# A change to a kernel

A Trainium2 kernel in raw Bass. Each change is traced through the code before it is run; then its result is given, and at the end why.

## The inputs

From the reference program:

~~~python
D_MODEL = 1024
BATCH = 1
SEQ = 128
DEPTH = 2
DEC_BATCH = 1
DEC_SEQ = 512
PAST_LEN = 256
GRID_W = 64
N_EVEN = (DEPTH + 1) // 2
N_ODD = DEPTH // 2
N_MOD = 9
D_FF = 2816
EPS = 1e-6
ROPE_BASE = 10000.0
NEG = -1e30
MLA_HEADS = 8
MLA_NOPE = 64
MLA_ROPE = 32
MLA_QK = MLA_NOPE + MLA_ROPE
MLA_V = 64
MLA_Q_LORA = 256
MLA_KV_LORA = 128
M_HEADS = 4
M_DK = 64
M_DV = 128
M_CHUNK = 128
S_HEADS = 16
S_KV_HEADS = 4
S_GROUP = S_HEADS // S_KV_HEADS
S_HEAD_DIM = 64
S_WINDOW = 128
S_BLOCK = 128
DENSE_Q_BLOCK = 128
DENSE_SWEEP_KEYS = 2048
EVEN_SPLITS = (MLA_Q_LORA, MLA_KV_LORA, MLA_ROPE, M_HEADS * M_DK, M_HEADS * M_DK, M_HEADS * M_DV, M_HEADS * M_DV, 4 * M_HEADS)
EVEN_SPLIT_IDX = tuple(int(v) for v in np.cumsum(EVEN_SPLITS)[:-1])
EVEN_IN = sum(EVEN_SPLITS)
EVEN_MIX = MLA_HEADS * MLA_V + M_HEADS * M_DV
ODD_IN = (S_HEADS + 2 * S_KV_HEADS) * S_HEAD_DIM
ODD_MIX = S_HEADS * S_HEAD_DIM
kernel_name = 'hybrid_mla_mlstm_swa_flow_step'
~~~

The reference program's inputs, by name, type and shape:

~~~text
x_prompt: float32 [1, 128, 1024]
x_sample: float32 [1, 512, 1024]
cache_mla_ckv: float32 [1, 1, 256, 128]
cache_mla_krope: float32 [1, 1, 256, 32]
state_mlstm_C: float32 [1, 1, 2, 4, 64, 128]
state_mlstm_n: float32 [1, 1, 2, 4, 64]
state_mlstm_m: float32 [1, 1, 2, 4]
cache_swa_k: float32 [1, 1, 4, 256, 64]
cache_swa_v: float32 [1, 1, 4, 256, 64]
c: float32 [1, 1024]
c_ctx: float32 [1024]
ada_w: float32 [2, 1024, 9216]
ada_b: float32 [2, 9216]
norm_g: float32 [2, 6, 1024]
ffn_w_gate: float32 [2, 2, 1024, 2816]
ffn_w_up: float32 [2, 2, 1024, 2816]
ffn_w_down: float32 [2, 2, 2816, 1024]
even_w_in: float32 [1, 1024, 1968]
mla_g_qa: float32 [1, 256]
mla_g_kva: float32 [1, 128]
mla_w_qb: float32 [1, 256, 768]
mla_w_kvb: float32 [1, 128, 1024]
mlstm_gate_b: float32 [1, 16]
mlstm_g_out: float32 [1, 512]
even_w_out: float32 [1, 1024, 1024]
odd_w_in: float32 [1, 1024, 1536]
swa_sink: float32 [1, 16]
odd_w_out: float32 [1, 1024, 1024]
~~~

## The kernel

This version passes the check below. Parts that the changes do not touch are left out, as marked.

~~~python
from contextlib import ExitStack
import concourse.bass as bass
# ... lines 3 to 8 stand in the diff
P = 128
D = 1024
KT = D // P
CTX, LAT = 128, 512
T = CTX + LAT
TH = T // 2
PAST = 256
# ... lines 16 to 20 left out
MLA_HEADS, NOPE, ROPE, MLA_V, Q_LORA = 8, 64, 32, 64, 256
MLA_QK = NOPE + ROPE
M_HEADS, M_DK, M_DV = 4, 64, 128
CHUNKS = T // P
S_HEADS, KV_HEADS, HEAD = 16, 4, 64
KEYS = CTX + PAST + LAT
# ... lines 27 to 30 left out
def plan_stages():
# ... lines 32 to 38 left out
        order += [(f"gu{f}", FT, 8), (f"dn{f}", 8, 11)]
    for i, (name, blocks, tiles) in enumerate(order):
        stages[name] = dict(name=name, blocks=blocks, tiles=tiles, base=first,
# ... lines 42 to 56 stand in the diff
    with ExitStack() as ctx:
        def sb(name, shape, dt=F32):
            return ctx.enter_context(nc.sbuf_tensor(name, shape, dt))
        def sem(name):
            return ctx.enter_context(nc.semaphore(name))
        xT = sb("xT", [P, KT, T])
        w_raw = sb("w_raw", [P, 2, SLOT])
        w_hi = sb("w_hi", [P, 2, SLOT], F32R)
        w_lo = sb("w_lo", [P, 2, SLOT], F32R)
        ones = sb("ones", [P, P])
# ... lines 67 to 73 stand in the diff
        m_in = sb("m_in", [P, 8])
# ... lines 75 to 80 stand in the diff
                return scope.enter_context(nc.sbuf_tensor(name, shape, dt))
            cond = asb("cond", [P, KT, 2])
# ... lines 83 to 88 left out
        with ExitStack() as scope:
            def fsb(name, shape, dt=F32):
                return scope.enter_context(nc.sbuf_tensor(name, shape, dt))
            hx_hi = fsb("hx_hi", [P, KT, T], F32R)
            hx_lo = fsb("hx_lo", [P, KT, T], F32R)
# ... lines 94 to 102 left out
        with ExitStack() as scope:
            def esb(name, shape, dt=F32, s=scope):
                return s.enter_context(nc.sbuf_tensor(name, shape, dt))
# ... lines 106 to 112 left out
            with ExitStack() as even:
                pm = esb("pm", [P, 13, T], s=even)
# ... lines 115 to 129 stand in the diff
                    onehot = esb("onehot", [P, 8, P], s=ml)
                    rows3 = esb("rows3", [P, 3, T], s=ml)
                    acol = esb("acol", [P, CHUNKS, ROWS], s=ml)
# ... lines 133 to 141 left out
                    with ExitStack() as early:
                        rows = esb("rows", [P, 6, T], s=early)
                    hm = esb("hm", [P, M_HEADS, T], s=ml)
# ... lines 145 to 164 stand in the diff
        hi_done, lo_done, w_used = sem("hi_done"), sem("lo_done"), sem("w_used")
        act_chain, dve_chain, y_scaled = sem("act_chain"), sem("dve_chain"), sem("y_scaled")
        cond_act, cond_ready = sem("cond_act"), sem("cond_ready")
        row_ready, col_ready, mod_added, mods_ready = sem("row_ready"), sem("col_ready"), sem("mod_added"), sem("mods_ready")
        silu_done, mul_done, hhi_done, block_free = sem("silu_done"), sem("mul_done"), sem("hhi_done"), sem("block_free")
        sq_ready, ssq_done = sem("sq_ready"), sem("ssq_done")
        msq_ready, rstd_ready = sem("msq_ready"), sem("rstd_ready")
        x_ready, xsq_ready, xsq_used = sem("x_ready"), sem("xsq_ready"), sem("xsq_used")
        pre_ready, hxhi_ready, hx_ready = sem("pre_ready"), sem("hxhi_ready"), sem("hx_ready")
        out_stored = sem("out_stored")
        proj_done = sem("proj_done")
# ... lines 176 to 183 stand in the diff
        weigh_ready, gain_ready, state_ready = sem("weigh_ready"), sem("gain_ready"), sem("state_ready")
        numden_ready, head_done = sem("numden_ready"), sem("head_done")
        hm_sq, hm_sum, hm_rstd, hm_f, hm_hi, mix_ready = (sem("hm_sq"), sem("hm_sum"), sem("hm_rstd"), sem("hm_f"),
                                                         sem("hm_hi"), sem("mix_ready"))
        odd_swap, odd_rope = sem("odd_swap"), sem("odd_rope")
# ... lines 189 to 195 stand in the diff
            eng.wait_ge(chain, chained[chain.name])
        ada_w, ffn_gu, ffn_dn = io["ada_w"], io["ffn_gu"], io["ffn_dn"]
        def bank_pair(i):
            return ps[:, 2 * i:2 * i + 2, 0:TH]
        def halves(tile):
            return tile.rearrange("p (n t) -> p n t", n=2)
        def split_hi(act, c, slot, tiles, wait_used=True):
# ... lines 203 to 206 left out
        def split_lo(dve, c, slot, tiles, wait_used=True):
# ... lines 208 to 216 left out
        for layer in range(2):
# ... lines 218 to 233 left out
        def evacuated(i):
            a = sum(kind in BY_ACT for kind, _ in BUILD[:i])
            return a, i - a
# ... lines 237 to 416 stand in the diff
                    nc.tensor.matmul(ps[:, 4 + t % 4, :], swap_o[:], po[:, t, CTX:T], start=True,
                                     stop=True).then_inc(odd_swap, 1)
                for c in range(CHUNKS):
                    if c >= 4:
                        pe.wait_ge(odd_rope, 10 + c - 3)
# ... lines 422 to 426 left out
                pe.wait_ge(o_done, len(MLA_GROUPS) + len(SWA_GROUPS))
                return
            pe.wait_ge(lora_sq, 3)
            for j, (bank, first, last) in enumerate(((0, True, False), (0, False, True), (2, True, True))):
                for h in range(2):
# ... lines 432 to 439 stand in the diff
                if i >= 4:
                    a, d = evacuated(i - 3)
# ... lines 442 to 490 left out
            for i in range(2 * M_HEADS):
# ... lines 492 to 511 left out
                for c in range(CHUNKS):
                    cols = slice(c * P, (c + 1) * P)
# ... lines 514 to 528 left out
        def act_mixer(act, s):
            if s["layer"] == 1:
# ... lines 531 to 537 stand in the diff
            for j in range(3):
                nc.scalar.activation(y[:, j, :], pa[:, j, :], ACT.Square).then_inc(lora_sq, 1)
            act.wait_ge(lora_sum, 1)
            link(act, act_chain, nc.scalar.activation(halves(y[:, 3, :]), bank_pair(0), ACT.Ln, bias=eps_col[:, 0:1],
                                                      scale=1.0 / Q_LORA))
            link(act, act_chain, nc.scalar.activation(halves(y[:, 4, :]), bank_pair(1), ACT.Ln, bias=eps_col[:, 0:1],
                                                      scale=1.0 / P))
            nc.scalar.activation(y[:, 3:5, :], y[:, 3:5, :], ACT.Exp, scale=-0.5).then_inc(lora_rstd, 1)
            for i, (kind, h) in enumerate(BUILD):
# ... lines 547 to 549 left out
                pair = i % 4
                if kind in ("gi", "gf"):
                    j = int(kind == "gf")
                    ins = nc.scalar.copy(halves(tmp[0:ROWS, j, :]), ps[0:ROWS, 2 * pair:2 * pair + 2, 0:TH])
# ... lines 554 to 560 stand in the diff
            act.wait_ge(o_done, len(MLA_GROUPS))
            act.wait_ge(gate_rows, 1)
            link(act, act_chain, nc.scalar.activation(rows[0:ROWS, 5, :], rows[0:ROWS, 4, :], ACT.Abs))
            link(act, act_chain, nc.scalar.activation(rows[0:ROWS, 5, :], rows[0:ROWS, 5, :], ACT.Exp, scale=-1.0))
            nc.scalar.activation(rows[0:ROWS, 5, :], rows[0:ROWS, 5, :], ACT.Ln, bias=one_col[0:ROWS, 0:1]).then_inc(gate_act, 1)
            for c in range(CHUNKS):
                act.wait_ge(turn_ready, c + 1)
                pair = 2 * (c % 4)
# ... lines 569 to 583 left out
            for h in range(M_HEADS):
                act.wait_ge(hm_sum, h + 1)
                out = (decay, weigh, g_inter, floor_m)[h][:]
                link(act, act_chain, nc.scalar.activation(halves(out), bank_pair(h), ACT.Ln, bias=eps_col[:, 0:1],
                                                          scale=1.0 / M_DV))
                nc.scalar.activation(out, out, ACT.Exp, scale=-0.5).then_inc(hm_rstd, 1)
            for h in range(M_HEADS):
                act.wait_ge(hm_f, h + 1)
                nc.scalar.copy(hx_hi[:, 4 + h, :], hm[:, h, :]).then_inc(hm_hi, 1)
# ... lines 593 to 607 stand in the diff
                                               in1=y[:, 3, :], op0=ALU.mult, op1=ALU.mult).then_inc(lora_ready, 1)
            nc.vector.scalar_tensor_tensor(out=ckv_keys[:, 0:CTX], in0=pa[:, 2, 0:CTX], scalar=gains[:, 2:3],
# ... lines 610 to 616 stand in the diff
                link(dve, dve_chain, nc.vector.tensor_tensor(x, x, rope_e[rr, 0, :], ALU.mult))
                return nc.vector.tensor_tensor(x, x, y[rr, scratch, 0:LAT], ALU.add)
            for i, (kind, h) in enumerate(BUILD):
# ... lines 620 to 622 left out
                pair = i % 4
# ... lines 624 to 628 left out
                elif kind == "k":
                    ins = nc.vector.tensor_copy(kh[0:NOPE, h, :].rearrange("p (n t) -> p n t", n=2),
                                                ps[0:NOPE, 2 * pair:2 * pair + 2, 0:KEYS // 2])
# ... lines 632 to 637 stand in the diff
            B, A, M, G, F, SCR = range(6)
            nc.vector.tensor_scalar(rows[R, F, :], tmp[R, 1, :], row_bias[R, 1:2], None, ALU.add).then_inc(gate_rows, 1)
            link(dve, dve_chain, nc.vector.tensor_scalar(rows[R, A, :], tmp[R, 0, :], row_bias[R, 0:1], None, ALU.add))
# ... lines 641 to 649 left out
            def seen(row, d, c):
                if d == 0:
                    return rows[0:M_HEADS, row, c * P:(c + 1) * P], rows[0:M_HEADS, row, (c + 1) * P - 1:(c + 1) * P]
                part = rows[32:32 + M_HEADS, row, c * P:(c + 1) * P]
# ... lines 654 to 733 left out
            for h in range(M_HEADS):
# ... lines 735 to 738 left out
                nc.vector.tensor_tensor(hm[:, h, :], hm[:, h, :], pm[:, PM_O + h, :], ALU.mult).then_inc(hm_f, 1)
            for h in range(M_HEADS):
                dve.wait_ge(hm_hi, h + 1)
                nc.vector.tensor_tensor(hx_lo[:, 4 + h, :], hm[:, h, :], hx_hi[:, 4 + h, :].bitcast(F32),
                                        ALU.subtract).then_inc(mix_ready, 1)
        def sp_mixer_loads(sp, s):
# ... lines 745 to 762 stand in the diff
                sp.wait_ge(o_done, len(MLA_GROUPS))
                sp.dma_start(onehot[0:ROWS], io["onehot"]).then_inc(mix_loaded3, 16)
                sp.dma_start(state0[:], io["state0"]).then_inc(mix_loaded3, 16)
                sp.wait_ge(head_done, 8)
                sp.dma_start(io["out_state"], state_out[:]).then_inc(out_stored, 16)
                sp.dma_start(io["out_m"], m_in[0:ROWS, 6:7]).then_inc(out_stored, 16)
# ... lines 769 to 772 left out
        def _(sp):
# ... lines 774 to 815 left out
            for k in range(KT):
                sp.wait_ge(x_ready, KT * (len(SUBS) - 1) + k + 1)
                sp.dma_start(io["y"][:, k, :], xT[:, k, :]).then_inc(out_stored, 16)
            sp.wait_ge(out_stored, 16 * (KT + N_OUT))
# ... lines 820 to 825 stand in the diff
            nc.scalar.copy(cond_hl[:, :, 0:2], cond_silu[:]).then_inc(cond_act, 1)
            for q in range(2):
# ... lines 828 to 930 left out
        @block.vector
        def _(dve):
# ... lines 933 to 938 stand in the diff
                                    ALU.subtract).then_inc(cond_ready, 1)
            for q in range(2):
                split_lo(dve, q, q, 8, wait_used=False)
            def ada_group(g, par, last_tiles):
# ... lines 943 to 947 left out
                cols = ps[:, 2 + par, 0:8].rearrange("p (j c) -> p j c", c=2)
                nc.vector.tensor_tensor(mods[:, bass.ds(4 * g, 4), :], cols, ada_bias[:, bass.ds(4 * g, 4), :],
                                        ALU.add).then_inc(mod_added, 1)
            dve.wait_ge(in_loaded, CONSTS)
            with dve.Fori(0, 17) as i:
                for par in range(2):
                    ada_group(2 * i + par, par, 8)
# ... lines 955 to 961 stand in the diff
                        j = (layer * NMOD + 3 * sub + 1) * KT
                        last = nc.vector.scalar_tensor_tensor(out=mods[:, j:j + KT, ci], in0=mods[:, j:j + KT, ci],
# ... lines 964 to 966 left out
                        last = nc.vector.scalar_tensor_tensor(out=mods[:, j:j + KT, ci], in0=mods[:, j:j + KT, ci],
# ... lines 968 to 973 left out
            for si, s in enumerate(SUBS):
                n = si
                dve.wait_ge(rstd_ready, 2 * n + 1)
                def scaled(k):
                    if k >= 2:
                        dve.wait_ge(hx_ready, KT * n + k - 1)
                    for ci, (a, b) in enumerate(GROUPS):
                        last = nc.vector.scalar_tensor_tensor(out=tmp[:, k % 2, a:b], in0=xT[:, k, a:b],
# ... lines 982 to 1153 left out
                    pe.wait_ge(proj_done, 16 * s["layer"] + 2 * s["tiles_in"])
# ... lines 1155 to 1170 left out
def lay_out(inp):
# ... lines 1172 to 1260 left out
    w = f["odd_w_in"][0]
    wq = w[:, 0:D].reshape(D, S_HEADS, HEAD)[:, order].reshape(D, D)
# ... lines 1263 to 1269 stand in the diff
OUTS = {"y": (P, KT, T), "out_ckv": (P, CTX), "out_krope": (ROPE, CTX), "out_state": (P, 2, 2, 2 * P),
        "out_m": (ROWS, 1), "out_kv": (P, 4, CTX)}
# ... lines 1272 to 1280 left out
def kernel(**inputs):
# ... lines 1282 to 1285 left out
    io = {k[3:]: nc.dram_tensor(k, v.shape, mybir.dt.from_np(v.dtype), kind="ExternalInput").ap()
          for k, v in arrays.items()}
    for name, shape in OUTS.items():
        io[name] = nc.dram_tensor("res_" + name, shape, F32, kind="ExternalOutput").ap()
# ... lines 1290 to 1292 left out
~~~

## The check

Each version is built for the chip and then run in the instruction-level simulator with its race detector on. The run must end, and the outputs must be finite and agree with the reference within bounds. A version can fail by a data race, a semaphore race, a deadlock, NaN or inf, wrong values, a read of memory that it has not written, or a refusal by the build. The simulator fills memory that was never written with NaN and refuses most reads of bytes that still belong to an earlier tile.

## Change 1, to the kernel above

~~~diff
--- before.py
+++ after.py
@@ -3,6 +3,7 @@
 from concourse import mybir
 F32 = mybir.dt.float32
 F32R = mybir.dt.float32r
+BF16 = mybir.dt.bfloat16
 ACT = mybir.ActivationFunctionType
 ALU = mybir.AluOpType
 AX = mybir.AxisListType
@@ -42,15 +43,25 @@
                             next_tiles=order[i + 1][2] if i + 1 < len(order) else 0)
         first += 2 * blocks
     return stages
-def attention_plan():
-    mla, swa = [], []
-    for h in range(MLA_HEADS):
-        mla.append([("mla", h, -1, 0)])
-        mla.append([("mla", h, n, n) for n in range(LAT // P)])
-    for g in range(KV_HEADS):
-        for n in range(-1, LAT // P):
-            swa.append([("swa", g, n, i) for i in range(S_HEADS // KV_HEADS)])
-    return mla, swa
+def attention_plan(layer):
+    steps, g, u, b = [], 0, 0, 0
+    for lay in range(2):
+        out = []
+        for h in range((MLA_HEADS, KV_HEADS)[lay]):
+            for ns in (((-1, 0),), ((-1, 0), (1,), (2,), (3,)))[lay]:
+                step = []
+                for n in ns:
+                    if lay == 0:
+                        size, local, past = (1, (0, 1), 0) if n < 0 else (LAT // P, (0, (KEYS - CTX) // P), 0)
+                    else:
+                        size, past = S_HEADS // KV_HEADS, 0 if n < 0 else PAST // P
+                        local = (0, 1) if n < 0 else (max(n - 1, 0), min(n + 2, LAT // P))
+                    keys = local[1] - local[0] + past
+                    step.append(dict(g=g, u=u, b=b, h=h, n=n, size=size, local=local, keys=keys, r=64 * (h % 2)))
+                    g, u, b = g + 1, u + size, b + keys
+                out.append(step)
+        steps.append(out)
+    return steps[layer]
 def build(nc, io, upto=99):
     S = plan_stages()
     N_CHUNKS = max(s["base"] + 2 * s["blocks"] for s in S.values())
@@ -67,7 +78,8 @@
         eps_col = sb("eps_col", [P, 1])
         mods = sb("mods", [P, 2 * NMOD * KT, 2])
         rstd = sb("rstd", [P, T])
-        small = sb("small", [P, 64])
+        maxes = sb("maxes", [P, 4, 4])
+        sink_e = sb("sink_e", [P, 4, 4])
         neg_sink = sb("neg_sink", [P, 2 * S_HEADS])
         gains = sb("gains", [P, 8])
         row_bias = sb("row_bias", [P, 3])
@@ -75,6 +87,11 @@
         one_col = sb("one_col", [P, 1])
         ident = sb("ident", [P, P])
         causal = sb("causal", [P, 2, P])
+        ones_r = sb("ones_r", [P, P], F32R)
+        ident_b = sb("ident_b", [P, P], BF16)
+        causal_b = sb("causal_b", [P, 2, 4, P], BF16)
+        sink_half = sb("sink_half", [P, 3, 64])
+        neg_m = sb("neg_m", [P, 4, 4], F32R)
         ps = ctx.enter_context(nc.psum_tensor("ps", [P, 8, 512], F32))
         with ExitStack() as scope:
             def asb(name, shape, dt=F32):
@@ -115,15 +132,12 @@
                 with ExitStack() as mla:
                     qh = esb("qh", [P, MLA_HEADS, T], s=mla)
                     kh = esb("kh", [P, MLA_HEADS, KEYS], s=mla)
-                    vtok = esb("vtok", [P, KEYS // P, MLA_HEADS * MLA_V], s=mla)
+                    vtok = esb("vtok", [P, KEYS // P, MLA_HEADS // 2, 3, MLA_V], s=mla)
                     with ExitStack() as part:
                         pa = esb("pa", [P, 3, T], s=part)
                         w_qb = esb("w_qb", [P, 2, MLA_HEADS * MLA_QK], s=part)
-                        w_kvb = esb("w_kvb", [P, 2, MLA_HEADS * 64], s=part)
-                        ckv_keys = esb("ckv_keys", [P, KEYS], s=part)
                     with ExitStack() as part:
-                        prob_e = esb("prob_e", [P, 2, 768], s=part)
-                        probT_e = esb("probT_e", [P, 6, 512], s=part)
+                        prob_e = esb("prob_e", [P, 3, 512], s=part)
                 with ExitStack() as ml:
                     vaug = esb("vaug", [P, CHUNKS, M_HEADS, 2 * P], s=ml)
                     ktok = esb("ktok", [P, CHUNKS, M_HEADS * M_DK], s=ml)
@@ -145,20 +159,30 @@
                     hs = esb("hs", [P, T], s=ml)
             with ExitStack() as odd:
                 po = esb("po", [P, 12, T], s=odd)
-                v_new = esb("v_new", [P, CHUNKS, KV_HEADS * HEAD], s=odd)
-                v_old = esb("v_old", [P, PAST // P, KV_HEADS * HEAD], s=odd)
+                v_new = esb("v_new", [P, CHUNKS, KV_HEADS // 2, 3, HEAD], s=odd)
+                v_old = esb("v_old", [P, PAST // P, KV_HEADS // 2, 3, HEAD], s=odd)
                 k_old = esb("k_old", [P, 2, PAST], s=odd)
                 rope_o = esb("rope_o", [P, 2, LAT], s=odd)
                 swap_o = esb("swap_o", [P, P], s=odd)
                 turned = esb("turned", [P, 2, LAT], s=odd)
-                prob_o = esb("prob_o", [P, 2, 768], s=odd)
-                probT_o = esb("probT_o", [P, 6, 512], s=odd)
+                prob_o = esb("prob_o", [P, 3, 512], s=odd)
+                diag_o = odd.enter_context(nc.sbuf_tensor("diag_o", [P, 4, 4, P], F32R))
+                sink_diag = esb("sink_diag", [P, 4, 4, P], s=odd)
+                out_o = esb("out_o", [P, 2, 2, 512], s=odd)
         with ExitStack() as scope:
             for name, shape in (("y_", [P, KT, T]), ("sq_", [P, 2, T]), ("ssq_", [P, T])):
                 scope.enter_context(nc.sbuf_tensor(name, shape, F32))
             rope_e = scope.enter_context(nc.sbuf_tensor("rope_e", [P, 2, LAT], F32))
             swap_e = scope.enter_context(nc.sbuf_tensor("swap_e", [P, ROPE], F32))
             pick_rows = scope.enter_context(nc.sbuf_tensor("pick_rows", [P, 2, ROWS], F32))
+            w_kvb = scope.enter_context(nc.sbuf_tensor("w_kvb", [P, 2, MLA_HEADS * 64], F32))
+            ckv_keys = scope.enter_context(nc.sbuf_tensor("ckv_keys", [P, KEYS], F32))
+        with ExitStack() as scope:
+            scope.enter_context(nc.sbuf_tensor("hx_hi_mla", [P, KT // 2, T], F32))
+            with ExitStack() as part:
+                out_e = part.enter_context(nc.sbuf_tensor("out_e", [P, 2, 2, 512], F32))
+            scope.enter_context(nc.sbuf_tensor("hx_rest", [P, KT, T], F32))
+            diag_e = scope.enter_context(nc.sbuf_tensor("diag_e", [P, 4, 4, P], F32R))
         in_loaded = sem("in_loaded")
         const_ready = sem("const_ready")
         raw_ready = [sem("raw_ready0"), sem("raw_ready1")]
@@ -176,8 +200,10 @@
         mix_loaded, mix_loaded2, mix_loaded3 = sem("mix_loaded"), sem("mix_loaded2"), sem("mix_loaded3")
         lora_sq, lora_sum, lora_rstd, lora_ready = sem("lora_sq"), sem("lora_sum"), sem("lora_rstd"), sem("lora_ready")
         built, built_act, built_dve = sem("built"), sem("built_act"), sem("built_dve")
-        s_ready, negm_ready, p_ready, pn_ready = sem("s_ready"), sem("negm_ready"), sem("p_ready"), sem("pn_ready")
-        pt_psum, pt_ready, o_ready, ohi_done, o_done = sem("pt_psum"), sem("pt_ready"), sem("o_ready"), sem("ohi_done"), sem("o_done")
+        s_ready, max_done, diag_ready, st_ready = sem("s_ready"), sem("max_done"), sem("diag_ready"), sem("st_ready")
+        sink_arg, sink_exp, sink_ready, attn_const = sem("sink_arg"), sem("sink_exp"), sem("sink_ready"), sem("attn_const")
+        p_ready, pv_done, o_ready, o_scaled = sem("p_ready"), sem("pv_done"), sem("o_ready"), sem("o_scaled")
+        ohi_done, o_done = sem("ohi_done"), sem("o_done")
         gate_act, gate_rows, rows_ready = sem("gate_act"), sem("gate_rows"), sem("rows_ready")
         turn_ready, turn_act, turn_dve = sem("turn_ready"), sem("turn_act"), sem("turn_dve")
         kq_ready, decay_arg, decay_ready = sem("kq_ready"), sem("decay_arg"), sem("decay_ready")
@@ -189,7 +215,8 @@
         chained = {}
         CONSTS = 9 * 16
         N_OUT = 4 * (upto > 1) + (upto > 4)
-        MLA_GROUPS, SWA_GROUPS = attention_plan()
+        MLA_GROUPS, SWA_GROUPS = [sum(attention_plan(layer), []) for layer in range(2)]
+        KB = KEYS // P
         def link(eng, chain, ins):
             chained[chain.name] = chained.get(chain.name, 0) + 1
             ins.then_inc(chain, 1)
@@ -237,180 +264,221 @@
         QPOS = {h: BUILD.index(("q", h)) for h in range(MLA_HEADS)}
         def pair_flat(i):
             return ps[:, 2 * i:2 * i + 2, :].rearrange("p b c -> p (b c)")
-        def unit_shape(unit):
-            mixer, h, n, i = unit
-            if n < 0:
-                return 512 - P, 512, 1, (0, 1)
-            if mixer == "mla":
-                return 128, 896, 6, (0, 6)
-            lo, hi = max(n - 1, 0), min(n + 2, LAT // P)
-            return 512 - P * (hi - lo), 512 + PAST, hi - lo + 2, (lo, hi)
-        def units_of(groups):
-            return [(u, g, unit, unit[3] == len(group) - 1 or len(group) == 1)
-                    for g, group in enumerate(groups) for u, unit in [(0, x) for x in group]]
-        def numbered(layer):
-            u = sum(len(g) for g in MLA_GROUPS) * layer
-            g0 = len(MLA_GROUPS) * layer
-            out = []
-            for g, group in enumerate((MLA_GROUPS, SWA_GROUPS)[layer]):
-                for j, unit in enumerate(group):
-                    out.append((u, g0 + g, unit, len(group), j == len(group) - 1))
-                    u += 1
-            return out
         def seq_dir(i):
             return i // 2, i % 2
         def pe_attention(pe, layer):
-            units = numbered(layer)
-            probT = (probT_e, probT_o)[layer]
-            prob = (prob_e, prob_o)[layer]
-            n_units = len(units)
-            def scores(u, g, unit, size, last):
-                mixer, h, n, i = unit
-                a, b, blocks, (lo, hi) = unit_shape(unit)
+            steps = attention_plan(layer)
+            prob, diag = (prob_e, prob_o)[layer], (diag_e, diag_o)[layer]
+            def key_block(g, j):
+                if layer == 0:
+                    c = 0 if g["n"] < 0 else CTX + j * P
+                    return kh[0:MLA_QK, g["h"], c:c + P]
+                rs, p, local = slice(g["r"], g["r"] + 64), g["h"] // 2, g["local"][1] - g["local"][0]
+                if g["n"] < 0:
+                    return po[rs, 8 + p, 0:CTX]
+                if j < local:
+                    c = CTX + (g["local"][0] + j) * P
+                    return po[rs, 8 + p, c:c + P]
+                return k_old[rs, p, (j - local) * P:(j - local + 1) * P]
+            def unit_scores(g, i):
+                u = g["u"] + i
                 if u >= 2:
-                    pe.wait_ge(p_ready, u - 1)
+                    pe.wait_ge(max_done, u - 1)
                 bank = 2 * (u % 2)
-                if mixer == "mla":
-                    q0 = 0 if n < 0 else CTX + n * P
-                    query = qh[0:MLA_QK, h, q0:q0 + P]
-                    parts = [kh[0:MLA_QK, h, 0:CTX]] if n < 0 else [kh[0:MLA_QK, h, CTX:CTX + 384],
-                                                                    kh[0:MLA_QK, h, CTX + 384:KEYS]]
+                q0 = 0 if g["n"] < 0 else CTX + g["n"] * P
+                a, b = score_columns(layer, g)
+                if layer == 0:
+                    q0 += i * P
+                    query = qh[0:MLA_QK, g["h"], q0:q0 + P]
+                    k0 = 0 if g["n"] < 0 else CTX
+                    parts = [kh[0:MLA_QK, g["h"], k0:k0 + 512 - a], kh[0:MLA_QK, g["h"], CTX + 512 - a:CTX + b - a]]
                 else:
-                    p, r = h // 2, 64 * (h % 2)
-                    q0 = 0 if n < 0 else CTX + n * P
-                    query = po[r:r + 64, 4 * p + i, q0:q0 + P]
-                    parts = ([po[r:r + 64, 8 + p, 0:CTX]] if n < 0 else
-                             [po[r:r + 64, 8 + p, CTX + lo * P:CTX + hi * P], k_old[r:r + 64, p, :]])
-                w0 = 512 - a
-                ins = nc.tensor.matmul(ps[:, bank, a:512], query, parts[0], start=True, stop=True)
-                if len(parts) > 1:
+                    rs, p, (lo, hi) = slice(g["r"], g["r"] + 64), g["h"] // 2, g["local"]
+                    query = po[rs, 4 * p + i, q0:q0 + P]
+                    k0 = 0 if g["n"] < 0 else CTX + lo * P
+                    parts = [po[rs, 8 + p, k0:k0 + 512 - a], k_old[rs, p, :]]
+                masks = []
+                if layer == 1 and g["n"] >= 0:
+                    if lo < g["n"]:
+                        masks.append((a, 0))
+                    if hi > g["n"] + 1:
+                        masks.append((512 - P, 1))
+                ins = nc.tensor.matmul(ps[:, bank, a:512], query, parts[0], start=True, stop=not masks)
+                for c, side in masks:
+                    ins = nc.tensor.matmul(ps[:, bank, c:c + P], ident_b[:], causal_b[:, side, 0, :], start=False,
+                                           stop=True)
+                if b > 512:
                     ins = nc.tensor.matmul(ps[:, bank + 1, 0:b - 512], query, parts[1], start=True, stop=True)
                 ins.then_inc(s_ready, 1)
-            def turn(u, g, unit, size, last):
-                blocks = unit_shape(unit)[2]
-                pe.wait_ge(pn_ready, u + 1)
-                if u >= 1:
-                    pe.wait_ge(pt_ready, u)
-                flat = pair_flat(2)
-                for j in range(blocks):
-                    ins = nc.tensor.transpose(flat[:, j * P:(j + 1) * P], prob[:, u % 2, j * P:(j + 1) * P], ident[:])
-                ins.then_inc(pt_psum, 1)
-            def values(u, g, unit, size, last):
-                mixer, h, n, i = unit
-                _, _, blocks, (lo, hi) = unit_shape(unit)
-                pe.wait_ge(pt_ready, u + 1)
-                if g >= 2:
-                    pe.wait_ge(o_done, g - 1)
-                r = 64 * (h % 2)
-                for j in range(blocks):
-                    if mixer == "mla":
-                        v = vtok[:, 0 if n < 0 else 1 + j, h * MLA_V:(h + 1) * MLA_V]
-                    elif n < 0:
-                        v = v_new[:, 0, h * HEAD:(h + 1) * HEAD]
-                    elif j < hi - lo:
-                        v = v_new[:, 1 + lo + j, h * HEAD:(h + 1) * HEAD]
-                    else:
-                        v = v_old[:, j - (hi - lo), h * HEAD:(h + 1) * HEAD]
-                    ins = nc.tensor.matmul(ps[r:r + 64, 6 + g % 2, 0:size * P], v, probT[:, j, 0:size * P],
-                                           start=(j == 0), stop=(j == blocks - 1))
-                ins.then_inc(o_ready, 1)
-            for t in range(n_units + 2):
-                if t < n_units:
-                    scores(*units[t])
-                if 1 <= t <= n_units:
-                    turn(*units[t - 1])
-                if t >= 2 and units[t - 2][4]:
-                    values(*units[t - 2])
+            def block_scores(g, j):
+                b, width = g["b"] + j, g["size"] * P
+                if j == 0:
+                    pe.wait_ge(diag_ready, g["g"] + 1)
+                if b >= 2:
+                    pe.wait_ge(p_ready, b - 1)
+                out = ps[:, 4 + b % 2, 0:width]
+                nc.tensor.matmul(out, ones_r[:], diag[:, g["g"] % 4, 0:g["size"], :].rearrange("p i q -> p (i q)"),
+                                 start=True, stop=False)
+                if layer == 0:
+                    q0 = 0 if g["n"] < 0 else CTX
+                    ins = nc.tensor.matmul(out, key_block(g, j), qh[0:MLA_QK, g["h"], q0:q0 + width], start=False,
+                                           stop=True)
+                else:
+                    rs, p, n, c = slice(g["r"], g["r"] + 64), g["h"] // 2, g["n"], g["local"][0] + j
+                    q0 = 0 if n < 0 else CTX + n * P
+                    side = {n - 1: 1, n + 1: 0}.get(c) if n >= 0 and c < g["local"][1] else None
+                    ins = nc.tensor.matmul(out.rearrange("p (i q) -> p i q", q=P), key_block(g, j),
+                                           po[rs, 4 * p:4 * p + 4, q0:q0 + P], start=False, stop=side is None)
+                    if side is not None:
+                        ins = nc.tensor.matmul(out, ident_b[:], causal_b[:, side].rearrange("p i q -> p (i q)"),
+                                               start=False, stop=True)
+                ins.then_inc(st_ready, 1)
+            def block_values(g, j):
+                h, n, width, b = g["h"], g["n"], g["size"] * P, g["b"] + j
+                pe.wait_ge(p_ready, b + 1)
+                if j == 0 and g["g"] >= 2:
+                    pe.wait_ge(o_scaled, g["g"] - 1)
+                if layer == 0:
+                    v = vtok[:, 0 if n < 0 else 1 + j, h // 2]
+                elif n < 0:
+                    v = v_new[:, 0, h // 2]
+                elif j < g["local"][1] - g["local"][0]:
+                    v = v_new[:, 1 + g["local"][0] + j, h // 2]
+                else:
+                    v = v_old[:, j - (g["local"][1] - g["local"][0]), h // 2]
+                out, last = ps[:, 6 + g["g"] % 2, 0:width], j == g["keys"] - 1
+                cols = slice(64 * (h % 2), 64 * (h % 2) + P)
+                ins = nc.tensor.matmul(out, v.rearrange("p a d -> p (a d)")[:, cols], prob[:, b % 3, 0:width],
+                                       start=(j == 0), stop=last and layer == 0)
+                ins.then_inc(pv_done, 1)
+                if last and layer == 1:
+                    pe.wait_ge(sink_ready, g["g"] - len(MLA_GROUPS) + 1)
+                    ins = nc.tensor.matmul(out, sink_half[:].rearrange("p a d -> p (a d)")[:, cols],
+                                           sink_diag[:, g["g"] % 4].rearrange("p i q -> p (i q)"), start=False, stop=True)
+                    ins.then_inc(o_ready, 1)
+            pe.wait_ge(attn_const, 6)
+            for unit in units_of(steps[0]):
+                unit_scores(*unit)
+            blocks = []
+            for t, step in enumerate(steps):
+                own = [(g, j) for g in step for j in range(g["keys"])]
+                ahead = units_of(steps[t + 1]) if t + 1 < len(steps) else []
+                per = -(-len(ahead) // max(len(own) - 2, 1))
+                for i, (g, j) in enumerate(own):
+                    blocks.append((g, j, ahead[i * per:(i + 1) * per]))
+            for i, (g, j, ahead) in enumerate(blocks):
+                block_scores(g, j)
+                for unit in ahead:
+                    unit_scores(*unit)
+                if i:
+                    block_values(*blocks[i - 1][0:2])
+            block_values(*blocks[-1][0:2])
+        def units_of(step):
+            return [(g, i) for g in step for i in range(g["size"])]
+        def score_columns(layer, g):
+            if g["n"] < 0:
+                return 512 - P, 512
+            if layer == 0:
+                return 128, 896
+            return 512 - P * (g["local"][1] - g["local"][0]), 512 + PAST
         def act_attention(act, layer):
-            units = numbered(layer)
+            steps = attention_plan(layer)
             scale = (MLA_QK ** -0.5, HEAD ** -0.5)[layer]
-            prob, probT = (prob_e, prob_o)[layer], (probT_e, probT_o)[layer]
-            n_units = len(units)
-            for t in range(n_units + 3):
-                if t < n_units:
-                    u, g, unit, size, last = units[t]
-                    a, b, blocks, _ = unit_shape(unit)
-                    act.wait_ge(negm_ready, u + 1)
-                    if u >= 2:
-                        act.wait_ge(pt_psum, u - 1)
-                    c = u % 2
-                    ins = nc.scalar.activation(prob[:, c, 0:b - a], pair_flat(c)[:, a:b], ACT.Exp,
-                                               bias=small[:, c:c + 1], scale=scale, accum_out=small[:, 2 + c:3 + c])
-                    if layer == 1:
-                        head = 4 * unit[1] + unit[3]
-                        ins = nc.scalar.activation(small[:, 6 + c:7 + c], small[:, c:c + 1], ACT.Exp,
-                                                   bias=neg_sink[:, head:head + 1])
-                    ins.then_inc(p_ready, 1)
-                if 1 <= t <= n_units:
-                    u, g, unit, size, last = units[t - 1]
-                    blocks, i = unit_shape(unit)[2], (unit[3] if size > 1 else 0)
-                    act.wait_ge(pt_psum, u + 1)
-                    if i == 0 and g >= 1:
-                        act.wait_ge(o_ready, g)
-                    nc.scalar.copy(probT[:, 0:blocks, i * P:(i + 1) * P],
-                                   pair_flat(2)[:, 0:blocks * P].rearrange("p (j q) -> p j q", q=P)).then_inc(pt_ready, 1)
-                if t >= 3 and units[t - 3][4]:
-                    u, g, unit, size, last = units[t - 3]
-                    act.wait_ge(o_ready, g + 1)
-                    dst, src = mixed(hx_hi, unit, g, size)
-                    nc.scalar.copy(dst, src).then_inc(ohi_done, 1)
-        def mixed(buf, unit, g, size):
-            mixer, h, n, i = unit
-            r = 64 * (h % 2)
-            src = ps[r:r + 64, 6 + g % 2, 0:size * P]
-            if mixer == "mla":
+            prob, outs = (prob_e, prob_o)[layer], (out_e, out_o)[layer]
+            def round_output(g):
+                act.wait_ge(o_scaled, g["g"] + 1)
+                dst, src = mixed(hx_hi, g, outs)
+                nc.scalar.copy(dst, src).then_inc(ohi_done, 1)
+            waiting = []
+            for step in steps:
+                if layer == 1:
+                    for g in step:
+                        act.wait_ge(sink_arg, g["g"] - len(MLA_GROUPS) + 1)
+                        nc.scalar.activation(sink_e[:, g["g"] % 4, :], sink_e[:, g["g"] % 4, :],
+                                             ACT.Exp).then_inc(sink_exp, 1)
+                for i, (g, j) in enumerate((g, j) for g in step for j in range(g["keys"])):
+                    b, width = g["b"] + j, g["size"] * P
+                    act.wait_ge(st_ready, b + 1)
+                    if b >= 3:
+                        act.wait_ge(pv_done, b - 2)
+                    nc.scalar.activation(prob[:, b % 3, 0:width], ps[:, 4 + b % 2, 0:width], ACT.Exp,
+                                         scale=scale).then_inc(p_ready, 1)
+                    if i >= 3 and waiting:
+                        round_output(waiting.pop(0))
+                for g in waiting:
+                    round_output(g)
+                waiting = list(step)
+            for g in waiting:
+                round_output(g)
+        def mixed(buf, g, outs):
+            h, n, r = g["h"], g["n"], g["r"]
+            src = outs[r:r + 64, g["g"] % 2, 1, 0:g["size"] * P]
+            if g["g"] < len(MLA_GROUPS):
                 return (buf[r:r + 64, h // 2, 0:CTX] if n < 0 else buf[r:r + 64, h // 2, CTX:T]), src
             c0 = 0 if n < 0 else CTX + n * P
             return buf[r:r + 64, 4 * (h // 2):4 * (h // 2) + 4, c0:c0 + P], src.rearrange("p (i q) -> p i q", q=P)
         def dve_attention(dve, layer):
-            units = numbered(layer)
+            steps = attention_plan(layer)
             scale = (MLA_QK ** -0.5, HEAD ** -0.5)[layer]
-            prob = (prob_e, prob_o)[layer]
-            n_units = len(units)
-            for t in range(n_units + 3):
-                if t < n_units:
-                    u, g, unit, size, last = units[t]
-                    a, b, blocks, (lo, hi) = unit_shape(unit)
-                    c = u % 2
-                    flat = pair_flat(c)
-                    dve.wait_ge(s_ready, u + 1)
-                    if layer == 1 and unit[2] >= 0:
-                        n = unit[2]
-                        ins = None
-                        if lo < n:
-                            ins = nc.vector.tensor_tensor(flat[:, a:a + P], flat[:, a:a + P], causal[:, 0, :], ALU.add)
-                        if hi > n + 1:
-                            e = 512 - P
-                            ins = nc.vector.tensor_tensor(flat[:, e:e + P], flat[:, e:e + P], causal[:, 1, :], ALU.add)
-                        link(dve, dve_chain, ins)
-                    link(dve, dve_chain, nc.vector.tensor_reduce(small[:, 8 + c:9 + c], flat[:, a:b], AX.X, ALU.max))
+            diag, outs = (diag_e, diag_o)[layer], (out_e, out_o)[layer]
+            def diagonal(out, column, slot):
+                return nc.vector.tensor_tensor(out[:, slot], ident[:].unsqueeze(1).broadcast_to((P, 4, P)),
+                                               column[:, slot, :].unsqueeze(2).broadcast_to((P, 4, P)), ALU.mult)
+            def maxima(step):
+                for g in step:
+                    a, b = score_columns(layer, g)
+                    slot, size = g["g"] % 4, g["size"]
+                    for i in range(size):
+                        u = g["u"] + i
+                        dve.wait_ge(s_ready, u + 1)
+                        nc.vector.tensor_reduce(maxes[:, slot, i:i + 1], pair_flat(u % 2)[:, a:b], AX.X,
+                                                ALU.max).then_inc(max_done, 1)
+                    dve.wait_ge(max_done, g["u"] + size)
                     if layer == 0:
-                        ins = nc.vector.tensor_scalar(small[:, c:c + 1], small[:, 8 + c:9 + c], -scale, None, ALU.mult)
+                        ins = nc.vector.tensor_scalar(neg_m[:, slot, 0:size], maxes[:, slot, 0:size], -1.0, None, ALU.mult)
                     else:
-                        head = S_HEADS + 4 * unit[1] + unit[3]
-                        ins = nc.vector.tensor_scalar(small[:, c:c + 1], small[:, 8 + c:9 + c], -scale,
-                                                      neg_sink[:, head:head + 1], ALU.mult, ALU.min)
-                    ins.then_inc(negm_ready, 1)
-                if 1 <= t <= n_units:
-                    u, g, unit, size, last = units[t - 1]
-                    a, b, blocks, _ = unit_shape(unit)
-                    c = u % 2
-                    dve.wait_ge(p_ready, u + 1)
+                        heads = slice(S_HEADS + 4 * g["h"], S_HEADS + 4 * g["h"] + 4)
+                        ins = nc.vector.scalar_tensor_tensor(out=neg_m[:, slot, :], in0=maxes[:, slot, :], scalar=-1.0,
+                                                             in1=neg_sink[:, heads], op0=ALU.mult, op1=ALU.min)
+                    link(dve, dve_chain, ins)
                     if layer == 1:
-                        link(dve, dve_chain, nc.vector.tensor_tensor(small[:, 2 + c:3 + c], small[:, 2 + c:3 + c],
-                                                                     small[:, 6 + c:7 + c], ALU.add))
-                    link(dve, dve_chain, nc.vector.reciprocal(small[:, 4 + c:5 + c], small[:, 2 + c:3 + c]))
-                    nc.vector.tensor_scalar(prob[:, c, 0:b - a], prob[:, c, 0:b - a], small[:, 4 + c:5 + c], None,
-                                            ALU.mult).then_inc(pn_ready, 1)
-                if t >= 3 and units[t - 3][4]:
-                    u, g, unit, size, last = units[t - 3]
-                    dve.wait_ge(ohi_done, g + 1)
-                    dst, src = mixed(hx_lo, unit, g, size)
-                    hi_part, _ = mixed(hx_hi, unit, g, size)
-                    nc.vector.tensor_tensor(dst, src, hi_part.bitcast(F32), ALU.subtract).then_inc(o_done, 1)
+                        heads = slice(4 * g["h"], 4 * g["h"] + 4)
+                        nc.vector.scalar_tensor_tensor(out=sink_e[:, slot, :], in0=neg_m[:, slot, :].bitcast(F32),
+                                                       scalar=scale, in1=neg_sink[:, heads], op0=ALU.mult,
+                                                       op1=ALU.add).then_inc(sink_arg, 1)
+                    diagonal(diag, neg_m, slot).then_inc(diag_ready, 1)
+            def low_output(g):
+                dve.wait_ge(ohi_done, g["g"] + 1)
+                dst, src = mixed(hx_lo, g, outs)
+                nc.vector.tensor_tensor(dst, src, mixed(hx_hi, g, outs)[0].bitcast(F32),
+                                        ALU.subtract).then_inc(o_done, 1)
+            maxima(steps[0])
+            waiting = []
+            for t, step in enumerate(steps):
+                if layer == 1:
+                    for g in step:
+                        dve.wait_ge(sink_exp, g["g"] - len(MLA_GROUPS) + 1)
+                        diagonal(sink_diag, sink_e, g["g"] % 4).then_inc(sink_ready, 1)
+                if t + 1 < len(steps):
+                    maxima(steps[t + 1])
+                for g in waiting:
+                    low_output(g)
+                for g in step:
+                    r, width, par = g["r"], g["size"] * P, g["g"] % 2
+                    if layer == 0:
+                        dve.wait_ge(pv_done, g["b"] + g["keys"])
+                    else:
+                        dve.wait_ge(o_ready, g["g"] - len(MLA_GROUPS) + 1)
+                    link(dve, dve_chain, nc.vector.reciprocal(outs[r:r + 64, par, 0, 0:width],
+                                                              ps[64 - r:P - r, 6 + par, 0:width]))
+                    nc.vector.tensor_tensor(outs[r:r + 64, par, 1, 0:width], ps[r:r + 64, 6 + par, 0:width],
+                                            outs[r:r + 64, par, 0, 0:width], ALU.mult).then_inc(o_scaled, 1)
+                waiting = step
+            for g in waiting:
+                low_output(g)
         def pe_mixer(pe, s):
             if s["layer"] == 1:
-                pe.wait_ge(mix_loaded, 16 * (11 + 4))
+                pe.wait_ge(mix_loaded, 16 * (9 + 5))
                 for t in range(10):
                     if t >= 4:
                         pe.wait_ge(odd_rope, t - 3)
@@ -432,8 +500,8 @@
                     ins = nc.tensor.matmul(ps[:, bank + h, 0:TH], ones[:], y[:, j, h * TH:(h + 1) * TH],
                                            start=first, stop=last)
             ins.then_inc(lora_sum, 1)
-            pe.wait_ge(mix_loaded, 16 * 11)
-            pe.wait_ge(mix_loaded2, 16 * 3)
+            pe.wait_ge(mix_loaded, 16 * 9)
+            pe.wait_ge(mix_loaded2, 16 * 5)
             pe.wait_ge(lora_ready, 3)
             for i, (kind, h) in enumerate(BUILD):
                 pair = i % 4
@@ -531,7 +599,8 @@
                 for c in range(CHUNKS):
                     act.wait_ge(odd_swap, 10 + c + 1)
                     act.wait_ge(odd_rope, 10 + c)
-                    nc.scalar.copy(v_new[:, c, :], ps[:, c % 4, 0:2 * P]).then_inc(odd_rope, 1)
+                    nc.scalar.copy(v_new[:, c, :, 0:3:2, :],
+                                   ps[:, c % 4, 0:2 * P].rearrange("p (a e d) -> p a e d", e=2, d=HEAD)).then_inc(odd_rope, 1)
                 act_attention(act, 1)
                 return
             act.wait_ge(proj_done, 16)
@@ -554,7 +623,8 @@
                 elif kind == "q":
                     ins = nc.scalar.copy(halves(qh[0:MLA_QK, h, :]), ps[0:MLA_QK, 2 * pair:2 * pair + 2, 0:TH])
                 else:
-                    ins = nc.scalar.copy(vtok[:, h, :], ps[:, 2 * pair, :])
+                    ins = nc.scalar.copy(vtok[:, h, :, 0:3:2, :],
+                                         ps[:, 2 * pair, :].rearrange("p (a e d) -> p a e d", e=2, d=MLA_V))
                 ins.then_inc(built_act, 1)
             act.wait_ge(out_stored, 32)
             act_attention(act, 0)
@@ -593,15 +663,18 @@
         def dve_mixer(dve, s):
             if s["layer"] == 1:
                 dve.wait_ge(proj_done, 16 + 12)
-                dve.wait_ge(mix_loaded, 16 * (11 + 4))
+                dve.wait_ge(mix_loaded, 16 * (9 + 5))
                 for t in range(10):
                     dve.wait_ge(odd_swap, t + 1)
                     nc.vector.tensor_tensor(turned[:, t % 2, :], ps[:, 4 + t % 4, :], rope_o[:, 1, :], ALU.mult)
                     link(dve, dve_chain, nc.vector.tensor_tensor(po[:, t, CTX:T], po[:, t, CTX:T], rope_o[:, 0, :], ALU.mult))
                     nc.vector.tensor_tensor(po[:, t, CTX:T], po[:, t, CTX:T], turned[:, t % 2, :],
                                             ALU.add).then_inc(odd_rope, 1)
+                nc.vector.memset(v_new[:, :, :, 1, :], 1.0)
+                nc.vector.memset(v_old[:, :, :, 1, :], 1.0)
                 dve_attention(dve, 1)
                 return
+            nc.vector.memset(vtok[:, :, :, 1, :], 1.0)
             dve.wait_ge(lora_rstd, 1)
             for j in range(2):
                 nc.vector.scalar_tensor_tensor(out=pa[:, j, :], in0=pa[:, j, :], scalar=gains[:, j:j + 1],
@@ -610,7 +683,7 @@
                                            in1=y[:, 4, 0:CTX], op0=ALU.mult, op1=ALU.mult)
             nc.vector.scalar_tensor_tensor(out=ckv_keys[:, CTX + PAST:KEYS], in0=pa[:, 2, CTX:T], scalar=gains[:, 2:3],
                                            in1=y[:, 4, CTX:T], op0=ALU.mult, op1=ALU.mult).then_inc(lora_ready, 1)
-            dve.wait_ge(mix_loaded2, 48)
+            dve.wait_ge(mix_loaded2, 16 * 5)
             rr = slice(NOPE, MLA_QK)
             def rotate(x, swapped, scratch):
                 nc.vector.tensor_tensor(y[rr, scratch, 0:LAT], swapped, rope_e[rr, 1, :], ALU.mult)
@@ -632,6 +705,7 @@
                 else:
                     ins = rotate(qh[rr, h, CTX:T], ps[rr, 2 * pair, :], 1 + h % 2)
                 ins.then_inc(built_dve, 1)
+            dve.wait_ge(out_stored, 32)
             dve_attention(dve, 0)
             dve.wait_ge(o_done, len(MLA_GROUPS))
             R = slice(0, ROWS)
@@ -745,18 +819,19 @@
             sp.wait_ge(w_used, s["chunk"])
             if s["layer"] == 0:
                 sp.dma_start(w_qb[:], io["w_qb"]).then_inc(mix_loaded, 16)
-                sp.dma_start(w_kvb[:], io["w_kvb"]).then_inc(mix_loaded, 16)
-                sp.dma_start(ckv_keys[:, CTX:CTX + PAST], io["ckv_old"]).then_inc(mix_loaded, 16)
                 for h in range(MLA_HEADS):
                     sp.dma_start(kh[NOPE:MLA_QK, h, CTX:CTX + PAST], io["krope_old"]).then_inc(mix_loaded, 16)
             else:
-                for dst, name in ((v_old, "v_old"), (k_old, "k_old"), (rope_o, "rope_o"), (swap_o, "swap_o")):
+                for e in range(2):
+                    sp.dma_start(v_old[:, :, :, 2 * e, :], io["v_old"][:, e]).then_inc(mix_loaded, 16)
+                for dst, name in ((k_old, "k_old"), (rope_o, "rope_o"), (swap_o, "swap_o")):
                     sp.dma_start(dst[:], io[name]).then_inc(mix_loaded, 16)
         def sp_mixer_loads2(sp, s):
             sp.wait_ge(w_used, s["chunk"] + 2 * s["tiles_in"])
             if s["layer"] == 0:
-                for dst, name in ((rope_e, "rope_e"), (swap_e, "swap_e"), (pick_rows, "pick_rows")):
+                for dst, name in ((rope_e, "rope_e"), (swap_e, "swap_e"), (pick_rows, "pick_rows"), (w_kvb, "w_kvb")):
                     sp.dma_start(dst[:], io[name]).then_inc(mix_loaded2, 16)
+                sp.dma_start(ckv_keys[:, CTX:CTX + PAST], io["ckv_old"]).then_inc(mix_loaded2, 16)
                 sp.wait_ge(lora_ready, 3)
                 sp.dma_start(io["out_ckv"], ckv_keys[:, 0:CTX]).then_inc(out_stored, 16)
                 sp.dma_start(io["out_krope"], pm[NOPE:MLA_QK, PM_GATES, 0:CTX]).then_inc(out_stored, 16)
@@ -820,6 +895,11 @@
         @block.scalar
         def _(act):
             act.wait_ge(in_loaded, CONSTS)
+            act.wait_ge(const_ready, 1)
+            nc.scalar.copy(ones_r[:], ones[:]).then_inc(attn_const, 1)
+            nc.scalar.copy(ident_b[:], ident[:]).then_inc(attn_const, 1)
+            for i in range(4):
+                nc.scalar.copy(causal_b[:, :, i, :], causal[:]).then_inc(attn_const, 1)
             nc.scalar.activation(cond_silu[:], cond[:], ACT.Silu).then_inc(cond_act, 1)
             act.wait_ge(cond_act, 1)
             act.wait_ge(cond_ready, 1)
@@ -933,6 +1013,10 @@
             nc.vector.memset(cond_hl[:].bitcast(F32), 0.0).then_inc(cond_ready, 1)
             nc.vector.memset(ones[:], 1.0).then_inc(const_ready, 1)
             nc.vector.memset(eps_col[:], EPS).then_inc(const_ready, 1)
+            nc.vector.memset(sink_half[:], 0.0).then_inc(dve_chain, 1)
+            chained[dve_chain.name] = 1
+            dve.wait_ge(dve_chain, 1)
+            nc.vector.memset(sink_half[:, 1, :], 1.0)
             nc.vector.memset(one_col[:], 1.0).then_inc(const_ready, 1)
             dve.wait_ge(cond_act, 2)
             nc.vector.tensor_tensor(cond_hl[:, :, 2:4], cond_silu[:], cond_hl[:, :, 0:2].bitcast(F32),
@@ -955,7 +1039,7 @@
             ada_group(34, 0, 8)
             ada_group(35, 1, 8)
             dve.wait_ge(mod_added, 36)
-            nc.vector.tensor_scalar(neg_sink[:, S_HEADS:], neg_sink[:, 0:S_HEADS], -1.0, None, ALU.mult)
+            nc.vector.tensor_scalar(neg_sink[:, S_HEADS:], neg_sink[:, 0:S_HEADS], -HEAD ** 0.5, None, ALU.mult)
             for layer in range(2):
                 for sub in range(3):
                     for ci in range(2):
@@ -1263,7 +1347,8 @@
     out["odd_in"] = tiles(np.concatenate([wq, w[:, D:]], 1))
     out["odd_out"] = tiles(f["odd_w_out"][0].reshape(S_HEADS, HEAD, D)[order].reshape(D, D))
     out["k_old"] = c(f["cache_swa_k"][0, 0].reshape(2, 2, PAST, HEAD).transpose(1, 3, 0, 2)).reshape(P, 2, PAST)
-    out["v_old"] = c(f["cache_swa_v"][0, 0].reshape(KV_HEADS, 2, P, HEAD).transpose(2, 1, 0, 3)).reshape(P, 2, -1)
+    v = f["cache_swa_v"][0, 0].reshape(2, 2, PAST // P, P, HEAD)
+    out["v_old"] = c(v.transpose(3, 1, 2, 0, 4))
     sk = np.broadcast_to(f["swa_sink"][0], (P, S_HEADS))
     out["sinks"] = c(sk)
     return out
~~~

### Trace

1. Hunks in order.
- A BF16 name is added. `attention_plan(layer)` now returns dicts with counters g (group), u (unit) and b (key block).
- `small` becomes `maxes` and `sink_e`. New: `ones_r`, `ident_b`, `causal_b`, `sink_half`, and `neg_m` [P,4,4] F32R.
- `vtok`, `v_new` and `v_old` take three 64-wide fields. `w_kvb` and `ckv_keys` move to the overlay scope. `out_e` and `diag_e` overlay hx. probT is gone.
- Semaphores are renamed. PE, ACT and DVE attention are rewritten. Waits on `mix_loaded` become 9 and 9+5, and `mix_loaded2` becomes 5.
- ACT gains six constant copies and DVE gains the `sink_half` memsets. `neg_sink` is scaled by -8. The host `v_old` gets a new layout.

2. Load counts. `w_qb` plus 8 `krope_old` loads give 9. Layer 1 has 2 `v_old` loads plus 3, giving 5. `mix_loaded2` has 4 in the tuple plus `ckv_old`, giving 5. All agree with the waits.

3. Overlays. Does `out_e` hit live mix data? `hx_hi_mla` is 4*640*4 = 10240 B, so `out_e` is 10240..18432 from the scope base. With hx_hi at that base, this is hx_hi[:,4:8], while MLA writes only h//2 = 0..3. `hx_rest` covers 10240..30720 and `diag_e` 30720..38912, which is inside hx_lo[:,4:8]. `diag_e` lies over `w_kvb` and `ckv_keys`. PE is past its build matmuls when `s_ready` rises, and the output DMA is covered by the added `dve.wait_ge(out_stored, 32)`. That closes. The declarations of y and of the ml state buffers are left out, so the larger odd scope cannot be checked against them.

4. Space. The even branch has `vtok` +7168, minus 4096+3584 for the moved tensors, so 512 B less. The fixed part grows by 3520 B. The odd scope goes from 67072 to 82944 B, still below the even scope's 117760. The full total cannot be formed.

5. Value matmul. For even h, cols 0:128 select v and ones, so sums land on partitions 64..127. The reciprocal reads `ps[64 - r:P - r, ...]` = 64..127. For odd h, cols 64:192 select ones and v, so sums land on 0..63, and with r=64 the read is 0..63. The middle fields come from the DVE memsets, the outer ones from ACT's `0:3:2` writes or the two DMAs. The matmul start flags clear each bank once per group (banks 6 and 7), and mask matmuls use start=False after a whole-bank start. For the value matmul, closed.

6. Sink arithmetic. neg_m = min(-max, -8*sink), and 0.125*neg_m + sink is the exponent of the sink term. This agrees with exp(scale*(s - m)) in the blocks.

7. Unit and block pipeline. Layer 0, step 0: g0 (size 1, keys 1) and g1 (size 4, keys 7), units 0..4, blocks 0..7. PE scores u=2 after `max_done`>=1, and DVE supplies that from u=0. Block 2 waits `p_ready`>=1. The prob slot b%3 waits `pv_done` b-2. For g2, `block_values` waits `o_scaled`>=1, given in DVE iteration 0 after maxima(step 1). Those maxima need units 5..9, issued beside step 0's blocks: 8 blocks, per = ceil(5/6) = 1, so all five are issued before the end. No cycle appears.

8. Middle and last, layer 1. A KV head gives steps {16,17},{18},{19},{20}. g=22 waits `o_scaled`>=21, meaning groups 0..20, all in earlier steps. DVE writes diag slot g%4 for step t+1 after its pv_done or o_ready wait on step t-1. For g=21 and 22 the earlier users are 17 and 18, both finished. `sink_arg`, `sink_exp` and `sink_ready` run in step order. No deadlock.

9. Constants. ACT reads `ones` after `const_ready`>=1, and the first increment comes from the `ones` memset. `attn_const` gets 1+1+4 = 6 and PE waits 6. The `sink_half` middle memset follows a `dve_chain` wait. Closed.

10. What does `diagonal` read? `column[:, slot, :].unsqueeze(2).broadcast_to((P, 4, P))` takes all four columns of the slot. In layer 0 the writer is `nc.vector.tensor_scalar(neg_m[:, slot, 0:size], maxes[:, slot, 0:size], ...)`. For g0, size=1 and slot=0, so only neg_m[:,0,0] is written, while the next instruction reads neg_m[:,0,0:4]. Does anything write neg_m[:,0,1:4] earlier? `neg_m` is a new name. The diff holds no memset or DMA for it, and the left-out lines are unchanged and cannot name it. It sits in the outermost allocation, so no earlier tile shares those bytes. They therefore hold the NaN fill.

11. Is it harmless because PE reads only `diag[:, slot, 0:size, :]`? The values reaching PE are indeed finite, so the outputs would be right. The DVE read itself still covers unwritten bytes. Slot 2 (g2, g6, ...) repeats it, since groups with n<0 are always even-numbered in layer 0. It happens on every schedule.

12. Operand types. `neg_m` goes into `diagonal` as F32R next to F32 `ident`, without the bitcast used elsewhere. The Trainium skill does not say that such a mix is refused. It remains a small build risk.

13. Weighing. The read of neg_m[:,0,1:4] at the first `diagonal` is certain and comes early. It would be reported as an unwritten read, or else as NaN on the way. The unseen ml buffers against the larger odd scope are only a possibility. The forecast is a failure at the first layer-0 diagonal.

Verdict before the run: it reads memory that it has not written, or goes out of bounds (chance of passing: 23 in 100).

### Result

The version read memory that it had not written, or went out of bounds.

~~~text
RuntimeError: Attempt to read data for sbuf tensor neg_m (id: 27) accessed memory that's partially uninitialized
~~~

## Why change 1 failed

Another version passed the same check. Against the failing version:

~~~diff
--- before.py
+++ after.py
@@ -306,7 +306,7 @@
                 ins = nc.tensor.matmul(ps[:, bank, a:512], query, parts[0], start=True, stop=not masks)
                 for c, side in masks:
                     ins = nc.tensor.matmul(ps[:, bank, c:c + P], ident_b[:], causal_b[:, side, 0, :], start=False,
-                                           stop=True)
+                                           stop=(c, side) == masks[-1])
                 if b > 512:
                     ins = nc.tensor.matmul(ps[:, bank + 1, 0:b - 512], query, parts[1], start=True, stop=True)
                 ins.then_inc(s_ready, 1)
@@ -368,10 +368,10 @@
                     blocks.append((g, j, ahead[i * per:(i + 1) * per]))
             for i, (g, j, ahead) in enumerate(blocks):
                 block_scores(g, j)
+                if i:
+                    block_values(*blocks[i - 1][0:2])
                 for unit in ahead:
                     unit_scores(*unit)
-                if i:
-                    block_values(*blocks[i - 1][0:2])
             block_values(*blocks[-1][0:2])
         def units_of(step):
             return [(g, i) for g in step for i in range(g["size"])]
@@ -421,9 +421,10 @@
             steps = attention_plan(layer)
             scale = (MLA_QK ** -0.5, HEAD ** -0.5)[layer]
             diag, outs = (diag_e, diag_o)[layer], (out_e, out_o)[layer]
-            def diagonal(out, column, slot):
-                return nc.vector.tensor_tensor(out[:, slot], ident[:].unsqueeze(1).broadcast_to((P, 4, P)),
-                                               column[:, slot, :].unsqueeze(2).broadcast_to((P, 4, P)), ALU.mult)
+            def diagonal(out, column, slot, size=4):
+                shape = (P, size, P)
+                return nc.vector.tensor_tensor(out[:, slot, 0:size], ident[:].unsqueeze(1).broadcast_to(shape),
+                                               column[:, slot, 0:size].unsqueeze(2).broadcast_to(shape), ALU.mult)
             def maxima(step):
                 for g in step:
                     a, b = score_columns(layer, g)
@@ -446,7 +447,7 @@
                         nc.vector.scalar_tensor_tensor(out=sink_e[:, slot, :], in0=neg_m[:, slot, :].bitcast(F32),
                                                        scalar=scale, in1=neg_sink[:, heads], op0=ALU.mult,
                                                        op1=ALU.add).then_inc(sink_arg, 1)
-                    diagonal(diag, neg_m, slot).then_inc(diag_ready, 1)
+                    diagonal(diag, neg_m, slot, size).then_inc(diag_ready, 1)
             def low_output(g):
                 dve.wait_ge(ohi_done, g["g"] + 1)
                 dst, src = mixed(hx_lo, g, outs)
~~~

In layer 0, `maxima` fills only part of a slot: `neg_m[:, slot, 0:size]`. For the first group `size` is 1, so only column 0 of slot 0 is written. The next DVE instruction, `diagonal(diag, neg_m, slot)`, reads `column[:, slot, :]` broadcast to `(P, 4, P)`, which is all four columns. No printed line writes columns 1 to 3 before it, hence "partially uninitialized" for `neg_m`. The first group is the likely place, since the message names only the tensor.

The repair gives `diagonal` a `size`, slices `column[:, slot, 0:size]` and `out[:, slot, 0:size]`, and passes `size` from `maxima`. The read then equals the write, which cures it. The deciding rule is the check's own: no read of memory that was never written.

For this fault only the checker objects. By the code, PE takes `diag[:, g["g"] % 4, 0:g["size"], :]`, so the products of stale columns are never consumed. Layer 1 writes all four columns.

The failing version also holds a deadlock later, in layer 1, which this error hid (not run). It would stop a chip as well, since it is a cycle of semaphore waits; see hindsight.

The trace in hindsight. The forecast was right; step 10 decided it with the size 1 write against the four-column read, and step 11 rightly judged the outputs unharmed by this read.

Step 7, "keys 7", "blocks 0..7", "8 blocks, per = ceil(5/6)": (896-128)/128 is 6 keys, blocks 0..6, 7 blocks, ceil(5/5) = 1. Its conclusion for layer 0 stands.

Step 8, "No deadlock": false. At g=20 (4 keys) 8 units lie ahead, so `per` is 4. After `block_scores`, PE issues units 60 to 63 before g=19's last `block_values`. Unit 62 waits `max_done` >= 61. DVE stands at 60, waiting `o_ready` >= 4 from g=19.

The passing run settles step 12's operand doubt and step 3's and 4's space doubts; step 3 rested partly on left-out declarations.

To carry over. When a helper broadcasts a whole slot while its writer fills only `0:size`, compare both extents at the smallest size. When one engine's look-ahead units precede the values another engine waits for, run the largest look-ahead by hand, not just the first.
